# A change to a kernel

A Trainium2 kernel in Tile. Each change is traced through the code before it is run; then its result is given, and at the end why.

## The inputs

From the reference program:

~~~python
D_MODEL = 1024
BATCH = 1
SEQ = 512
DEPTH = 1
LN_EPS = 1e-5
RMS_EPS = 1e-6
GLA_HEADS = 4
GLA_DK = D_MODEL // 2
GLA_DV = D_MODEL
GLA_HK = GLA_DK // GLA_HEADS
GLA_HV = GLA_DV // GLA_HEADS
GLA_GATE_RANK = 16
GLA_TAU = 16.0
GLA_CHUNK = 64
MLA_HEADS = 8
MLA_Q_RANK = 384
MLA_KV_RANK = 256
MLA_NOPE = 128
MLA_ROPE = 64
MLA_V = 128
MLA_QK = MLA_NOPE + MLA_ROPE
ROPE_THETA = 10000.0
Q_BLOCK = 128
D_FF = 4 * D_MODEL
N_BRANCH = 2
DEEPNORM_ALPHA = (2.0 * DEPTH) ** 0.25
DEEPNORM_BETA = (8.0 * DEPTH) ** -0.25
IN_SPLITS = (GLA_DK, GLA_DK, GLA_DV, GLA_DV, GLA_GATE_RANK, MLA_Q_RANK, MLA_KV_RANK + MLA_ROPE, N_BRANCH * D_MODEL)
D_IN = sum(IN_SPLITS)
kernel_name = 'hybrid_gla_mla_deepnorm_block'
~~~

The reference program's inputs, by name, type and shape:

~~~text
x: float32 [1, 512, 1024]
positions: int32 [1, 512]
ln_in_g: float32 [1024]
ln_in_b: float32 [1024]
w_in: float32 [1, 1024, 5840]
w_gla_a2: float32 [1, 16, 512]
b_gla_a2: float32 [1, 512]
gla_norm_g: float32 [1, 1024]
w_o_gla: float32 [1, 1024, 1024]
q_a_norm_g: float32 [1, 384]
w_q_b: float32 [1, 384, 1536]
kv_a_norm_g: float32 [1, 256]
w_kv_b: float32 [1, 256, 2048]
w_o_mla: float32 [1, 1024, 1024]
b_gate: float32 [1, 2048]
w_out: float32 [1, 1024, 1024]
ln1_g: float32 [1, 1024]
ln1_b: float32 [1, 1024]
w_ff1: float32 [1, 1024, 4096]
w_ff2: float32 [1, 4096, 1024]
ln2_g: float32 [1, 1024]
ln2_b: float32 [1, 1024]
~~~

## The kernel

This version passes the check below. Parts that the changes do not touch are left out, as marked.

~~~python
import math
from contextlib import ExitStack
import numpy as np
import concourse.bass as bass
import concourse.tile as tile
from concourse import mybir
from concourse._compat import with_exitstack
F32 = mybir.dt.float32
F32R = mybir.dt.float32r
BF = mybir.dt.bfloat16
I32 = mybir.dt.int32
U8 = mybir.dt.uint8
AF = mybir.ActivationFunctionType
ALU = mybir.AluOpType
AX = mybir.AxisListType
P = 128
T = 512
D = 1024
NT = T // P
NK = D // P
LN_EPS = 1e-5
RMS_EPS = 1e-6
GH = 4
HV = 256
MH = 8
QR = 384
KVR = 256
NOPE = 128
ROPE = 64
HQ = NOPE + ROPE
DFF = 4 * D
ALPHA = 2.0 ** 0.25
C_Q, C_K, C_V, C_R, C_A, C_G = 0, 512, 1024, 2048, 3072, 3792
LAT = 720
LQ = 16
LKV = 400
LKR = 656
MAGIC = 12582912.0
# ... lines 39 to 41 left out
PI_F = float(np.nextafter(np.float32(math.pi), np.float32(0.0)))
LEVELS = (1, 2, 4, 8, 16, 32, 64)
PACK_A = P + 2 * NK
PACK_B = 3 + 2 + NK + GH + 2 * NK + 2 * NK + P + 32
@with_exitstack
def tile_hybrid_block(ctx: ExitStack, tc: tile.TileContext, I, out, dbg=None):
    nc = tc.nc
    dbg = dbg or {}
    consts = ctx.enter_context(tc.tile_pool(name="consts", bufs=1))
    pa = ctx.enter_context(tc.tile_pool(name="pa", bufs=32))
    pb = ctx.enter_context(tc.tile_pool(name="pb", bufs=22))
    sm = ctx.enter_context(tc.tile_pool(name="sm", bufs=4))
    pm = ctx.enter_context(tc.tile_pool(name="pm", bufs=4, space=bass.MemoryType.PSUM))
    px = ctx.enter_context(tc.tile_pool(name="px", bufs=4, space=bass.MemoryType.PSUM))
    pd = ctx.enter_context(tc.tile_pool(name="pd", bufs=1, space=bass.MemoryType.DRAM))
    uid = [0]
    def nm(s):
        uid[0] += 1
        return f"{s}_{uid[0]}"
    TAG_C = ('h0', 'qn', 'PT1', 'res', 'bc', 'T1', 'T2')
    TAG_W = {'wraw': 3, 'whi': 2, 'wlo': 2}
    def A(shape, dt=F32, n="a"):
        tag, bufs = ("C", 8) if n in TAG_C else (n, TAG_W[n]) if n in TAG_W else ("A", 24)
        return pa.tile(shape, dt, tag=tag, bufs=bufs, name=nm(n))
    def B(shape, dt=F32, n="b"):
        return pb.tile(shape, dt, tag="B", name=nm(n))
    def S(shape, dt=F32, n="s"):
        return sm.tile(shape, dt, tag=n, name=nm(n))
    def DR(shape, n):
        n = nm(n)
        return pd.tile(shape, F32, tag=n, name=n)
    def MM(n="mm"):
        return pm.tile([P, T], F32, tag="mm", name=nm(n))
    def PX(shape=(P, T), dt=F32, n="px"):
        return px.tile(list(shape), dt, tag="px", name=nm(n))
    def f(ap):
        return ap.bitcast(F32)
# ... lines 79 to 83 left out
    mm = nc.tensor.matmul
    def bcast_row(name):
        t = A([P, D], F32, "bc")
        src = I[name]
        nc.scalar.dma_start(t, bass.AP(tensor=src.tensor, offset=src.offset, ap=[[0, P], [1, D]]))
        return t
    def split(src, hi, lo, scale=None):
        if scale is None:
            act(hi, src, AF.Copy)
            return vtt(lo, src, f(hi), op=ALU.subtract)
        else:
            act(hi, src, AF.Copy, scale=scale)
            return stt(lo, src, scale, f(hi), op0=ALU.mult, op1=ALU.subtract)
    ca = consts.tile([P, PACK_A], F32, name="ca")
    nc.scalar.dma_start(ca, I["c_pack_a"])
    xt = []
    def load_x(*tts):
        for tt in tts:
            t = A([P, D], F32, "x")
            for c in (slice(0, T), slice(T, D)) if tt == 0 else (slice(0, D),):
                nc.sync.dma_start(t[:, c], I["x"][tt * P:(tt + 1) * P, c])
            xt.append(t)
# ... lines 106 to 109 left out
    mhalf = consts.tile([P, 8], F32, name="mhalf")
    nc.vector.memset(mhalf, -0.5)
    identr = consts.tile([P, P], F32R, name="identr")
    identb = consts.tile([P, P], BF, name="identb")
    negb = consts.tile([P, P], BF, name="negb")
    stream = []
    st = {"dma": 0, "spl": 0, "gates": ()}
    DMA_AHEAD, SPLIT_AHEAD = 2, 1
    later = {}
    def plan(name, c0, n, k_lo=0, k_hi=None, heads=None, res=False, per=2):
        w = I[name]
        K = w.shape[0] // P
        k_hi = K if k_hi is None else k_hi
        idx = []
        for k0 in range(k_lo, k_hi, per):
            nk = min(per, k_hi - k0)
            if heads is None:
                src = w.rearrange("(k p) n -> p k n", p=P)
                dmas = [(slice(0, nk), src[:, k0:k0 + nk, c0:c0 + n], None)]
            else:
                hw, h0, nh = heads
                src = w.rearrange("(k p) (h c) -> p k h c", p=P, c=hw)
                cw = n // nh
                dmas = [(kk, src[:, k0 + kk, h0:h0 + nh, c0:c0 + cw], cw) for kk in range(nk)]
            idx.append(len(stream))
            stream.append({"dmas": dmas, "nk": nk, "n": n, "res": res})
        return {"idx": idx, "nk": k_hi - k_lo, "per": per}
# ... lines 137 to 149 left out
    def pump(i):
        fetch(i + 1 + DMA_AHEAD)
        while st["spl"] < min(len(stream), i + 2 + SPLIT_AHEAD):
# ... lines 153 to 167 left out
            if "post2" in e:
                later[st["spl"] + 2] = lambda p=e["post2"], r=raw: p(r)
            later.pop(st["spl"], lambda: None)()
            st["spl"] += 1
    def weights(pl, k):
        per = pl["per"]
        i = pl["idx"][k // per]
        pump(i)
        hi, lo = stream[i]["w"]
        return hi[:, k % per, :], lo[:, k % per, :]
    active = []
    def spawn(g):
        active.append(g)
        return g
    def step(g):
        try:
            next(g)
        except StopIteration:
            active.remove(g)
    WID = [2]
    def tick(width):
        for g in list(active[:width or WID[0]]):
            step(g)
    def finish(*gs):
        while any(g in active for g in gs):
            for g in list(active):
                if g in gs:
                    step(g)
    def part(x, i, c):
        return x[i][:, c] if isinstance(x, tuple) else x[:, i, c]
    def gemm_fm(pl, xs, n, evac, width=None, toks=slice(0, T), accs=None, guard=None):
        na = n // P
        accs = accs or [MM() for _ in range(na)]
        for k in range(pl["nk"]):
            hi, lo = weights(pl, k)
            xh, xl = part(xs[k], 0, toks), part(xs[k], 1, toks)
            first, last = k == 0, k == pl["nk"] - 1
            for a in range(na):
                c = slice(a * P, (a + 1) * P)
                o = accs[a][:, toks]
                mm(o, hi[:, c], xh, start=first, stop=False)
                mm(o, hi[:, c], xl, start=False, stop=False)
                mm(o, lo[:, c], xh, start=False, stop=last)
            if not last:
                tick(width)
        if guard:
            guard()
        if evac is not None:
            for a in range(na):
                evac(a, accs[a])
                if a == na // 2 - 1:
                    pump(pl["idx"][-1] + 1)
        tick(width)
        return accs
    def gemm_tm(pls, xs, n, evac, width=None, tts=range(NT), guard=None, ks=None, accs=None, new=None, fine=False):
        accs = {} if accs is None else accs
        share = n <= 256 and len(pls) == 1 and len(tts) == NT
        nk = pls[0]["nk"]
        for k in ks or range(nk):
            ws = [weights(pl, k) for pl in pls]
            first, last = k == 0, k == nk - 1
            for tt in tts:
                c = slice(tt * P, (tt + 1) * P)
                xh, xl = xs[k][:, 0, c], xs[k][:, 1, c]
                for j, (hi, lo) in enumerate(ws):
                    if first:
                        if share and tt % 2:
                            accs[tt, j] = accs[tt - 1, j][:, 256:]
                        else:
                            accs[tt, j] = (new or MM)()
                    o = accs[tt, j][:, :n]
                    opens = first and not (share and tt % 2)
                    mm(o, xh, hi[:, :n], start=opens, stop=False, skip_group_check=share)
                    mm(o, xh, lo[:, :n], start=False, stop=False, skip_group_check=share)
                    mm(o, xl, hi[:, :n], start=False, stop=last, skip_group_check=share)
                if fine:
                    tick(width)
            if not last and not fine:
                tick(width)
        if evac is None:
            return accs
        if guard:
            guard()
        todo = [(tt, j) for tt in tts for j in range(len(pls))]
        for i, (tt, j) in enumerate(todo):
            evac(tt, j, accs[tt, j])
            if i == len(todo) // 2 - 1:
                pump(pls[-1]["idx"][-1] + 1)
        tick(width)
    HOMES = "wwrawarawawawa"
    half = LAT // 2
    PL = {}
    for i in range(2):
        PL["lat", i] = plan("w_in", C_A + i * half, half, res=True)
    PL["q"] = plan("w_in", C_Q, T)
    PL["k"] = plan("w_in", C_K, T)
    for hp in range(2):
        PL["v", hp] = plan("w_in", C_V + hp * T, T)
        PL["r", hp] = plan("w_in", C_R + hp * T, T)
    def plan_qr(g):
        PL["qr", g] = plan("w_q_b", NOPE, 4 * ROPE, heads=(HQ, 4 * g, 4))
    for mb in range(2):
        PL["g", 0, mb] = plan("w_in", C_G + mb * T, T)
    WQ = {}
    HOME = {"w": ("whi", "wlo"), "r": ("wraw", "wraw"), "a": ("xh", "xl")}
    FMO = (("11", 0), ("21", 1), ("t1", 2), ("22", 5), ("t2", 3), ("t3", 6), ("t4", 4))
    HELD = (("21", "f1"),)
    UNITS = {"g1": ("w_in", C_G + D), "f1": ("w_ff1", 3 * D)}
    def plan_src(key, seq, homes):
        PL[key] = []
        for n, op in enumerate(seq):
            PL[key].append(len(stream))
            stream.append({"src": lambda q=(key, op): WQ[q], "nk": 2, "n": T, "res": False, "ahead": 2,
                           "home": homes[n % len(homes)]})
    def u_src(key, i, j, g):
        name, c0 = UNITS[key]
        src = I[name].rearrange("(k p) n -> p k n", p=P)
        c0 += j * T + g * 256
        return src[:, i:8:2, c0:c0 + 256]
    def u_sum(key, a, to, g, x, new=None):
        src = WQ[key, (a, g)]
        t = WQ[key, (to, g)] = src if new is None else new
        with tc.issue_after(st["lo"].ins):
            vtt(t, src, x, op=ALU.add)
    def plan_unit(key, ops=[op for op, _ in FMO]):
        for op in ops:
            for g in range(2):
                PL[key, op, g] = len(stream)
                e = {"nk": 4, "n": 256, "res": False}
                if op[0] != "t" and (op, key) not in HELD:
                    e["dmas"] = [(slice(0, 4), u_src(key, int(op[0]) - 1, int(op[1]) - 1, g), None)]
                else:
                    e["src"] = lambda q=(key, (op, g)): WQ[q]
                if op == "22":
                    e["post"] = lambda raw, q=(key, "t1", "t2", g): u_sum(*q, raw)
                    if key == "f1":
                        e["post2"] = lambda raw, q=(key, "12", "t3", g): u_sum(*q, raw)
                elif op == "t2":
                    e["post2" if key == "f1" else "post"] = lambda raw, q=(key, "t2", "t4", g): u_sum(*q, WQ[q[0], ("21", q[3])])
                stream.append(e)
    plan_unit("g1")
    plan_qr(0)
    PL["yg", 0] = plan("w_o_gla", 0, T)
    def plan_pair(pr):
        PL["qn", pr] = plan("w_q_b", 0, 2 * P, heads=(HQ, 2 * pr, 2))
        PL["kn", pr] = plan("w_kv_b", 0, 2 * P, heads=(2 * P, 2 * pr, 2))
        PL["mv", pr] = plan("w_kv_b", P, 2 * P, heads=(2 * P, 2 * pr, 2))
    plan_pair(0)
    plan_qr(1)
    PL["yg", 1] = plan("w_o_gla", T, T)
    plan_pair(1)
    plan_pair(2)
    plan_pair(3)
    for mb in range(2):
        PL["ym", mb] = plan("w_o_mla", mb * T, T)
    def plan_zip(key, specs):
        pls = [{"idx": [], "nk": 8, "per": 2} for _ in specs]
        for k0 in range(0, 8, 2):
            for j, (name, c0, kb, res) in enumerate(specs):
                pls[j]["idx"] += plan(name, c0, T, kb + k0, kb + k0 + 2, res=res)["idx"]
        PL[key] = pls
    plan_zip("out", [("w_out", 0, 0, True), ("w_out", T, 0, True)])
    FC = 4
    F1 = [((0, 4), (4, 2), (6, 2))] + [tuple((b, 2) for b in range(0, 8, 2))] * 2 + [()]
    WIN = (("11", 0, 0), ("21", 0, 1), ("11", 1, 0), ("21", 1, 1), ("T1", 0, 2), ("T1", 1, 2), ("T2", 0, 3), ("T2", 1, 3),
           ("T4", 0, 4), ("T4", 1, 4), ("22", 0, 5), ("22", 1, 5), ("T3", 0, 6), ("T3", 1, 6))
    fb = 0
    for ci in range(FC):
        nb = 8
        for b, w in F1[ci]:
            PL["f1", ci, b] = plan("w_ff1", (fb + b) * P, w * P, res=(ci == 0 and b == 0), per=8 // w)
        if ci < FC - 1:
            plan_src(("f2", ci), [(op, hf) for op, hf, _ in WIN], HOMES)
        else:
            plan_unit("f1")
            plan_zip("f2last", [("w_ff2", 0, fb, True), ("w_ff2", T, fb, True)])
        fb += nb
    def ln_rows(src, dst, mv, on_act=False):
        bst = S([P, 2, 6], F32, "bst")
        for j in range(2):
            nc.vector.bn_stats(bst[:, j, :], src[:, j * T:(j + 1) * T])
        nc.vector.bn_aggr(mv, bst)
        vts(mv[:, 1:2], mv[:, 1:2], LN_EPS, None, op0=ALU.add)
        gtt(mv[:, 1:2], mv[:, 1:2], mhalf[:, 0:1], op=ALU.pow)
        if on_act:
            nmr = S([P, 1], F32, "nmr")
            end = stt(nmr, mv[:, 0:1], -1.0, mv[:, 1:2], op0=ALU.mult, op1=ALU.mult)
            for j in range(2):
                c = slice(j * T, (j + 1) * T)
                act(dst[:, c], src[:, c], AF.Identity, scale=mv[:, 1:2], bias=nmr)
            return end
        else:
            vts(dst, src, mv[:, 0:1], mv[:, 1:2], op0=ALU.subtract, op1=ALU.mult)
    def ln_transpose(rows, g, b, outs, hf, alt=False, n="h0"):
        tk = slice(hf * 256, (hf + 1) * 256)
        for k in range(NK):
            if len(outs) <= k:
                outs.append(A([P, 2, T], F32R, n) if n == "h0" else (B([P, T], F32R, n), B([P, T], F32R, n)))
            p = MM() if alt and k in (4, 5) else PX()
            for i in range(2):
                nc.tensor.transpose(p[:, i * P:(i + 1) * P], rows[2 * hf + i][:, k * P:(k + 1) * P], ident)
            tmp = B([P, 256], F32, "lnt")
            hi, lo = part(outs[k], 0, tk), part(outs[k], 1, tk)
            ha = act(hi, p[:, :256], AF.Identity, scale=g[:, k:k + 1], bias=b[:, k:k + 1])
            if alt and k % 2:
                act(tmp, p[:, :256], AF.Identity, scale=g[:, k:k + 1], bias=b[:, k:k + 1])
            else:
                vts(tmp, p[:, :256], g[:, k:k + 1], b[:, k:k + 1], op0=ALU.mult, op1=ALU.add)
            hd = vtt(lo, tmp, f(hi), op=ALU.subtract)
            if n == "h1":
                st["ln"] = (ha, hd)
            yield hd
    mvin = consts.tile([P, NT, 2], F32, name="mvin")
    hT = []
    def ln_in0():
        end = ln_rows(xt[0], xt[0], mvin[:, 0, :], on_act=True)
        with tc.issue_after(end.ins):
            ln_rows(xt[1], xt[1], mvin[:, 1, :])
        yield from ln_transpose(xt, g_in, b_in, hT, 0, alt=True)
# ... lines 387 to 390 left out
    cb = consts.tile([P, PACK_B], F32, name="cb")
# ... lines 392 to 394 left out
    posi = consts.tile([P, NT], I32, name="posi")
    nc.scalar.dma_start(posi, I["positions"].rearrange("(t p) -> p t", p=P))
    lmask = consts.tile([P, len(LEVELS), 64], U8, name="lmask")
# ... lines 398 to 403 left out
    hbg = consts.tile([P, 2 * NK], F32, name="hbg")
    cs2 = consts.tile([P, NT, ROPE], F32, name="cs2")
    sn2 = consts.tile([P, NT, ROPE], F32, name="sn2")
    def prep():
# ... lines 408 to 411 left out
        posf = consts.tile([P, NT], F32, name="posf")
# ... lines 413 to 437 left out
    def rope(src, cs, sn, dst, tmp, tmp2):
        vtt(tmp, src, cs, op=ALU.mult)
        vtt(tmp2[..., 0:32], src[..., 32:64], sn[..., 0:32], op=ALU.mult)
        vtt(tmp2[..., 32:64], src[..., 0:32], sn[..., 32:64], op=ALU.mult)
        gtt(dst, tmp, tmp2, op=ALU.add)
    lat = [None] * NT
    def ev_lat(i):
        def e(a, j, ps):
            if lat[a] is None:
                lat[a] = A([P, LAT], F32, "lat")
            if (a + i) % 2 == 0:
                nc.vector.tensor_copy(lat[a][:, i * half:(i + 1) * half], ps[:, :half])
            else:
                act(lat[a][:, i * half:(i + 1) * half], ps[:, :half], AF.Copy)
        return e
    QK = [None] * GH
    def ev_q(a, ps):
        QK[a] = A([P, 2, T], F32, "qk")
        act(QK[a][:, 1, :], ps, AF.Copy, scale=P ** -0.5)
    def ev_k(a, ps):
        nc.vector.tensor_copy(QK[a][:, 0, :], ps)
    qlT, ckT, qld, ckd, GL, KKs = [], [], [], [], [], []
    aT = B([80, T], F32R, "aT")
    wa = B([80, T], F32R, "wa")
    def rms_T(c0, n, g, outs, rest):
# ... lines 463 to 474 left out
        for k in range(n // P):
# ... lines 476 to 479 left out
            o = A([P, 2, T], F32R, "latT")
            split(p, o[:, 0, :], o[:, 1, :], scale=g[:, k:k + 1])
            outs.append(o)
            rest.append(DR([P, 2, T], "latd"))
# ... lines 484 to 495 left out
        at = B([16, T], F32, "at")
# ... lines 497 to 522 left out
    def latents2():
        yield from rms_T(LQ, QR, qag, qlT, qld)
        qlT.clear()
        yield from rms_T(LKV, KVR, kvg, ckT, ckd)
        ckT.clear()
        kr = B([P, NT, ROPE], F32, "kr")
        kt1 = B([P, NT, ROPE], F32, "kt1")
# ... lines 530 to 540 left out
        KK = A([P, 2, T], F32R, "KK")
# ... lines 542 to 550 left out
        KKs.append(KK)
    def lr(t2, s):
        v = t2[:, 0, :]
        return bass.AP(tensor=v.tensor, offset=v.offset, ap=[v.ap[0], [2 * s, T // (2 * s)], [T + s, 2], [1, s]])
    def pairs(v, s):
        return v.rearrange("p (n two s) -> p n two s", two=2, s=s)
    Vh = [None] * GH
    Rg = [None] * GH
    ogT = [None] * NK
    def proj_v(hp, guard=None):
        hs = (2 * hp, 2 * hp + 1)
        def e(a, j, ps):
            for i, h in enumerate(hs):
                if Vh[h] is None:
                    Vh[h] = (A([P, NT, HV], F32R, "vh"), A([P, NT, HV], F32R, "vl"))
                split(ps[:, i * HV:(i + 1) * HV], Vh[h][0][:, a, :], Vh[h][1][:, a, :])
        gemm_tm([PL["v", hp]], hT, T, e, guard=guard)
    def proj_r(hp):
        hs = (2 * hp, 2 * hp + 1)
        def e(a, j, ps):
            th = B([P, T], F32, "th")
            act(th, ps, AF.Tanh, scale=0.5)
            for i, h in enumerate(hs):
                if Rg[h] is None:
                    Rg[h] = A([P, NT, HV], F32, "rg")
                stt(Rg[h][:, a, :], th[:, i * HV:(i + 1) * HV], 1.0, ps[:, i * HV:(i + 1) * HV],
                    op0=ALU.add, op1=ALU.mult)
        gemm_tm([PL["r", hp]], hT, T, e)
    SS = [None] * GH
    def rows(s):
        return P - s if s >= 32 else P
    def gla_levels(h):
# ... lines 583 to 587 left out
        SD = B([P, NT, P], F32, "SD")
        SDf = SD.rearrange("p t i -> p (t i)")
        s128 = s256 = None
        def advance(s):
            Rv, Pv = pairs(rp[:, 0, :], s), pairs(rp[:, 1, :], s)
            n = T // (2 * s)
            gtt(Rv[:, :, 0, :], Rv[:, :, 0, :], Pv[:, :, 1, s - 1:s].to_broadcast([P, n, s]), op=ALU.add)
            gtt(Pv[:, :, 1, :], Pv[:, :, 1, :], Pv[:, :, 0, s - 1:s].to_broadcast([P, n, s]), op=ALU.add)
        def vec(s):
            E = B([P, T], F32, "E")
            act(pairs(E, s), lr(rp, s), AF.Exp, scale=1.0 / 16.0)
            M = B([P, T], F32, "M")
            vtt(pairs(M, s), pairs(E, s), lr(qk, s), op=ALU.mult)
            if s < 256:
                advance(s)
            return M
        def take(s, p):
# ... lines 605 to 612 left out
            elif s == 128:
                s128 = B([P, 2, 2, P], F32R, "s128")
                split(p[:, :256].rearrange("p (a b) -> p a b", b=P), s128[:, 0], s128[:, 1])
            else:
                s256 = A([P, 2, 2, 2 * P], F32R, "s256")
                split(p.rearrange("p (a b) -> p a b", b=256), s256[:, 0], s256[:, 1])
        q1 = B([P, NT, 64], F32, "q1")
        act(q1, pairs(rp[:, 1, :], 1)[:, :, 1, :], AF.Exp, scale=1.0 / 16.0)
        xs = [B([P, 2, 192], F32, "x1") for _ in range(2)]
        for i in range(2):
            t2 = slice(2 * i * P, 2 * (i + 1) * P)
            act(xs[i][:, :, :P], qk[:, 1, t2].rearrange("p (t i) -> p t i", i=P), AF.Copy)
            vtt(xs[i][:, :, P:], q1[:, 2 * i:2 * i + 2, :],
                qk[:, 1, t2].rearrange("p (t n two) -> p t n two", t=2, two=2)[:, :, :, 1], op=ALU.mult)
        advance(1)
        yield
        px1 = []
        for i in range(2):
            p = PX()
            for t in range(2):
                c = slice((2 * i + t) * P, (2 * i + t + 1) * P)
                mm(p[:, t * 192:(t + 1) * 192], qk[:, 0, c], xs[i][:, t, :], start=True, stop=True)
            px1.append(p)
        s = 2
        M = vec(2)
# ... lines 638 to 645 left out
        while s < T:
            p = PX()
            if s <= 64:
                for tt in range(NT):
                    c = slice(tt * P, (tt + 1) * P)
                    mm(p[:rows(s), tt * 64:(tt + 1) * 64].rearrange("p (n s) -> p n s", s=s),
                       M[:, tt * P:tt * P + rows(s)], pairs(M[:, c], s)[:, :, 1, :], start=True, stop=True)
# ... lines 653 to 663 left out
            if s < T:
                M = vec(s)
# ... lines 666 to 672 left out
    def gla_out(h):
        while SS[h] is None or Vh[h] is None or Rg[h] is None:
            yield
        sd, s128, s256 = SS[h]
        def blk(j, i, w):
            if i == j:
                return sd[:, w, i, :]
            if j // 2 == i // 2:
                return s128[:, w, j // 2, :]
            return s256[:, w, j, (i - 2) * P:(i - 1) * P]
        vh, vl = Vh[h]
        ss = S([P, NT], F32, "gss")
        ps = []
        for i in range(NT):
            if i % 2 == 0:
                ps.append(PX())
            o = ps[i // 2][:, (i % 2) * HV:(i % 2 + 1) * HV]
            for j in range(i + 1):
                mm(o, blk(j, i, 0), vh[:, j, :], start=j == 0, stop=False)
                mm(o, blk(j, i, 0), vl[:, j, :], start=False, stop=False)
                mm(o, blk(j, i, 1), vh[:, j, :], start=False, stop=j == i)
            sq = B([P, HV], F32, "osq")
            act(sq, o, AF.Square, accum_out=ss[:, i:i + 1])
            if i >= 1:
                yield
        vts(ss, ss, 4.0 / HV, 4.0 * RMS_EPS, op0=ALU.mult, op1=ALU.add)
        rs = S([P, NT], F32, "grs")
        gtt(rs, ss, mhalf[:, :NT], op=ALU.pow)
        yield
        og = [B([P, 2, HV], F32, "og") for _ in range(2)]
        for i in range(NT):
            o = ps[i // 2][:, (i % 2) * HV:(i % 2 + 1) * HV]
            stt(og[i // 2][:, i % 2, :], o, rs[:, i:i + 1], Rg[h][:, i, :], op0=ALU.mult, op1=ALU.mult)
        yield
        for kk in range(2):
            k = 2 * h + kk
            p = PX()
            for tt in range(NT):
                nc.tensor.transpose(p[:, tt * P:(tt + 1) * P], og[tt // 2][:, tt % 2, kk * P:(kk + 1) * P], ident)
            yield
            o = A([P, 2, T], F32R, "ogT")
            split(p, o[:, 0, :], o[:, 1, :], scale=glg[:, k:k + 1])
            ogT[k] = o
    omT = [None] * MH
    STAG = 3
    QS = [None] * MH
    scale = HQ ** -0.5
    def mla_qr(g):
        qst = []
        def ev_qr(a, j, ps):
            src = ps[:, :4 * ROPE].rearrange("p (h c) -> p h c", c=ROPE)
            csb = cs2[:, a, None, :].to_broadcast([P, 4, ROPE])
            snb = sn2[:, a, None, :].to_broadcast([P, 4, ROPE])
            if a == 0:
                pump(PL["qr", g]["idx"][-1] + 1)
            t1 = B([P, 4, ROPE], F32, "rt1")
            t2 = B([P, 4, ROPE], F32, "rt2")
            with tc.issue_after(st["lo"].ins):
                rope(src, csb, snb, t1, t1, t2)
            q2 = B([P, 4, 2, ROPE], F32R, "q2")
            split(t1, q2[:, :, 0, :], q2[:, :, 1, :], scale=scale)
            qst.append(q2)
        gemm_tm([PL["qr", g]], qlT, 4 * ROPE, ev_qr)
        def tr():
            for h in range(4):
                p = PX(dt=F32R)
                for tt in range(NT):
                    nc.tensor.transpose(p[:, tt * P:(tt + 1) * P], qst[tt][:, h].rearrange("p a b -> p (a b)"), identr)
                yield
                q = B([P, T], F32R, "QS")
                act(q, f(p), AF.Copy)
                QS[4 * g + h] = q
        return spawn(tr())
    def mla_pair(pr):
        vt = [None] * NT
        qn = [None] * 2
        kn = [None] * 2
        def ev_v(a, j, ps):
            t = B([P, 2, 256], F32R, "mv")
            split(ps[:, :256], t[:, 0, :], t[:, 1, :])
            vt[a] = t
        def ev_n(dst, sc):
            def e(a, ps):
                dst[a] = A([P, 2, T], F32R, "qn")
                split(ps, dst[a][:, 0, :], dst[a][:, 1, :], scale=sc)
            return e
        gemm_fm(PL["qn", pr], qlT, 256, ev_n(qn, scale))
        gemm_fm(PL["kn", pr], ckT, 256, ev_n(kn, None))
        return ([spawn(mla_head(2 * pr + a, a, qn[a], kn[a], vt)) for a in range(2)],
                lambda guard=None: gemm_tm([PL["mv", pr]], ckT, 256, ev_v, guard=guard))
    def mla_head(h, hl, qn, kn, vt):
        for _ in range((0 if h == MH - 1 else STAG) * hl):
            yield
        KK, qs = KKs[0], QS[h]
        Ps = []
        P02 = B([P, T], F32, "P02")
        for i in range(NT):
            n = P * (i + 1)
            nn = max(n, 2 * P)
            c = slice(i * P, (i + 1) * P)
            p = PX()
            o = p[:, :nn]
            mm(o, qn[:, 0, c], kn[:, 0, :nn], start=True, stop=False)
            mm(o, qn[:, 0, c], kn[:, 1, :nn], start=False, stop=False)
            mm(o, qn[:, 1, c], kn[:, 0, :nn], start=False, stop=False)
            mm(o, qs[:, c], KK[:, 0, :nn], start=False, stop=False)
            mm(o, qs[:, c], KK[:, 1, :nn], start=False, stop=False)
            mm(p[:, c], identb, negb, start=False, stop=True)
            mx = S([P, 1], F32, "mx")
            nc.vector.tensor_reduce(mx, p[:, :n], axis=AX.X, op=ALU.max, negate=True)
            Pm = P02[:, :P] if i == 0 else P02[:, P:] if i == 2 else B([P, T], F32, "Pm")
            sme = S([P, 1], F32, "sme")
            act(Pm[:, :n], p[:, :n], AF.Exp, bias=mx, accum_out=sme)
            nc.vector.reciprocal(sme, sme)
            vts(Pm[:, :n], Pm[:, :n], sme, None, op0=ALU.mult)
            Ps.append(Pm)
            if i != 0:
                yield
        PT = [A([P, 2, T], F32R, "PT0"), A([P, 2, T], F32R, "PT1"), B([P, 2, 256], F32R, "PT2")]
        plan_t = ([(i, 0, i) for i in range(4)], [(i - 1, 1, i) for i in range(1, 4)] + [(3, 3, 3)],
                  [(i - 2, 2, i) for i in range(2, 4)])
        for b, (pl, pt) in enumerate(zip(plan_t, PT)):
            n = len(pl) * P
            p = PX()
            for cc, j, i in pl:
                nc.tensor.transpose(p[:, cc * P:(cc + 1) * P], Ps[i][:, j * P:(j + 1) * P], ident)
            split(p[:, :n], pt[:, 0, :], pt[:, 1, :])
            if b != 1:
                yield
        PT0, PT1, PT2 = PT
        while vt[NT - 1] is None:
            yield
        o = PX()
        for j in range(NT):
            c = slice(hl * P, (hl + 1) * P)
            vh, vl = vt[j][:, 0, c], vt[j][:, 1, c]
            if j == 0:
                ph, pl, od = PT0[:, 0, :], PT0[:, 1, :], o
            elif j == 1:
                ph, pl, od = PT1[:, 0, :384], PT1[:, 1, :384], o[:, 128:]
            elif j == 2:
                ph, pl, od = PT2[:, 0, :], PT2[:, 1, :], o[:, 256:]
            else:
                ph, pl, od = PT1[:, 0, 384:], PT1[:, 1, 384:], o[:, 384:]
            mm(od, vh, ph, start=j == 0, stop=False)
            mm(od, vh, pl, start=False, stop=False)
            mm(od, vl, ph, start=False, stop=j == NT - 1)
        yield
        om = A([P, 2, T], F32R, "omT")
        st["om"] = split(o, om[:, 0, :], om[:, 1, :])
        omT[h] = om
    def ln_in1():
        for i in range(4):
            if i == 0:
                load_x(2)
            if i == 2:
                load_x(3)
            yield
        with tc.issue_after(last_in.ins):
            for tt in (2, 3):
                ln_rows(xt[tt], xt[tt], mvin[:, tt, :])
        yield
        yield from ln_transpose(xt, g_in, b_in, hT, 1, alt=False)
    t_ln1 = spawn(ln_in1())
    t_prep = None
    for hf in range(2):
        if hf == 1:
            finish(t_ln1)
            t_prep = spawn(prep())
        for i in range(2):
            gemm_tm([PL["lat", i]], hT, half, ev_lat(i), tts=(2 * hf, 2 * hf + 1))
    t_lat = spawn(latents())
    gemm_fm(PL["q"], hT, T, ev_q)
    t_lat2 = spawn(latents2())
    gemm_fm(PL["k"], hT, T, ev_k)
    finish(t_prep, t_lat)
    lv = [False] * GH
    def lane_levels():
        for h in range(GH):
            yield from gla_levels(h)
            lv[h] = True
    def lane_out():
        for h in range(GH):
            yield from gla_out(h)
    t_lv, t_out = spawn(lane_levels()), spawn(lane_out())
    def levels_upto(h):
        while not lv[h]:
            step(t_lv)
    WID[0] = 3
    proj_v(0)
    proj_r(0)
    finish(t_lat2)
    proj_v(1, lambda: levels_upto(1))
    proj_r(1)
    t_gla = [t_lv, t_out]
    def op_sums(srcs, new, ops):
        for p in range(4):
            raw = A([P, 2, T], F32, "hraw")
            for i in range(2):
                h = srcs[2 * p + i]
                vtt(raw[:, i], f(part(h, 0, slice(0, T))), f(part(h, 1, slice(0, T))), op=ALU.add)
            yield
            a11, a12, a21, a22 = raw[:, 0, :256], raw[:, 1, :256], raw[:, 0, 256:], raw[:, 1, 256:]
            X = A([P, 4, 256], F32, "hx")
            vtt(X[:, 0], a21, a22, op=ALU.subtract)
            vtt(X[:, 1], X[:, 0], a11, op=ALU.subtract)
# ... lines 879 to 881 left out
            o = {0: (0, 0), 1: (1, 0), 4: (1, 1)}
            o = {ph: tuple(part(srcs[2 * p + i], w, slice(256 * h, 256 * h + 256)) for w in range(2))
                 for ph, (i, h) in o.items()}
            xs = new()
            for i in range(2):
                xh, xl = xs[i]
                split(X[:, 2 * i:2 * i + 2], xh, xl)
                o[(2, 5)[i]], o[(3, 6)[i]] = (xh[:, 0], xl[:, 0]), (xh[:, 1], xl[:, 1])
            yield
            ops.append(o)
    def u_load(key, op, dma=nc.sync.dma_start):
        for g in range(2):
            t = WQ[key, (op, g)] = A([P, 4, 256], F32, "wq")
            dma(t, u_src(key, *{"21": (1, 0)}.get(op, (0, 1)), g))
            if op[0] == "t":
                nc.gpsimd.dma_start(t, u_src(key, *{"t1": (0, 0), "t3": (1, 1)}[op], g), accum_op=ALU.add)
    def unit(key, ops, evac, after=None, pb=None):
        bank, e1, e5, u2 = {}, {}, {}, {}
        def prod(op):
            ph = dict(FMO)[op]
            opens = ph in (0, 2, 1)
            for g in range(2):
# ... lines 904 to 909 left out
                for k in range(4):
# ... lines 911 to 913 left out
                    for a in range(2):
                        c = slice(a * P, (a + 1) * P)
                        oa = o[:, a * 256:(a + 1) * 256]
                        mm(oa, hi[:, k, c], xh, start=opens and k == 0 and a == 0, stop=False, skip_group_check=True)
# ... lines 918 to 934 left out
                    evac(1, 0, g, u2[g], True)
                elif ph == 6:
                    vtt(e5[g], e5[g], o, op=ALU.subtract)
                    evac(1, 1, g, e5[g], True)
                elif ph == 4:
                    evac(0, 1, g, o, False)
            if after:
                after(op)
        return prod
    def gemm_unit(key, ops, evac, after=None):
        prod = unit(key, ops, evac, after)
        for op, _ in FMO:
            prod(op)
    gt = [None] * NK
    def gate(br, m, ps, tk):
        if gt[m] is None:
            gt[m] = A([P, 2, T], F32, "gt")
        act(gt[m][:, br, tk], ps, AF.Tanh, scale=0.5, bias=hbg[:, br * NK + m:br * NK + m + 1])
    def ev_gate(j, i, g, ps, _):
        for a in range(2):
            gate(1, 4 * j + 2 * g + a, ps[:, a * 256:(a + 1) * 256], slice(256 * i, 256 * i + 256))
    hops = []
    def h_sums():
        yield from op_sums(hT,
                           lambda: [[B([P, 2, 256], F32R, "sh") for _ in range(2)] for _ in range(2)], hops)
    t_h = spawn(h_sums())
    u_load("g1", "t1")
    for mb in range(2):
        gemm_fm(PL["g", 0, mb], hT, T, lambda a, ps: gate(0, 4 * mb + a, ps, slice(0, T)))
    finish(*t_gla)
    def after(op):
        if op == "11":
            u_load("g1", "t3")
            u_load("g1", "21")
        if op in ("t2", "t4"):
            for outs, rest in {"t2": ((qlT, qld),), "t4": ((ckT, ckd),)}[op]:
                for d in rest:
                    outs.append(A([P, 2, T], F32R, "latT"))
                    nc.sync.dma_start(f(outs[-1]), d)
    gemm_unit("g1", hops, ev_gate, after)
    hT = hops = None
    def y_gla(mb):
        def ev_y(a, ps):
            g = gt[mb * 4 + a]
            stt(g[:, 0, :], g[:, 0, :], 1.0, ps, op0=ALU.add, op1=ALU.mult)
        gemm_fm(PL["yg", mb], ogT, T, ev_y)
    mT = []
    def y_mla(mb, guard=None):
        def ev_y2(a, ps):
            g = gt[mb * 4 + a]
            stt(g[:, 1, :], g[:, 1, :], 1.0, ps, op0=ALU.add, op1=ALU.mult)
            vtt(g[:, 0, :], g[:, 0, :], g[:, 1, :], op=ALU.add)
            m = A([P, 2, T], F32R, "mT")
            st["om"] = split(g[:, 0, :], m[:, 0, :], m[:, 1, :], scale=0.5)
            mT.append(m)
        gemm_fm(PL["ym", mb], omT_lazy, T, ev_y2, guard=guard)
    class Lazy:
        def __getitem__(self, h):
            while omT[h] is None:
                tick(2)
            return omT[h]
    omT_lazy = Lazy()
    mla_qr(0)
    WID[0] = 2
    y_gla(0)
    WID[0] = 4
    t0, mv = mla_pair(0)
    mv()
    mla_qr(1)
    y_gla(1)
    t1, mv = mla_pair(1)
    mv(lambda: finish(*t0))
    t2, mv = mla_pair(2)
    mv(lambda: finish(*t1))
    t3, mv = mla_pair(3)
    mv(lambda: finish(*t2))
    y_mla(0)
    res = []
    def residual():
        for tt in range(NT):
            t = A([P, D], F32, "res")
            nc.sync.dma_start(t, I["x"][tt * P:(tt + 1) * P, :])
            res.append(t)
            yield
        bg, bb = bcast_row("ln_in_g"), bcast_row("ln_in_b")
        yield
        act(bg, bg, AF.Copy, scale=ALPHA)
        act(bb, bb, AF.Copy, scale=ALPHA)
        yield
        while len(mT) < NK:
            yield
        for tt in range(NT):
            t = res[tt]
            with tc.issue_after(st["om"].ins):
                stt(t, t, mvin[:, tt, 0:1], bg, op0=ALU.subtract, op1=ALU.mult)
                stt(t, t, mvin[:, tt, 1:2], bb, op0=ALU.mult, op1=ALU.add)
            yield
    def ev_res(a, j, ps):
        vtt(res[a][:, j * T:(j + 1) * T], ps, res[a][:, j * T:(j + 1) * T], op=ALU.add)
    acc01 = {}
    t_res = spawn(residual())
    def out_early():
        gemm_tm(PL["out"], mT, T, None, tts=(0, 1), ks=range(4), accs=acc01, new=PX)
    y_mla(1, out_early)
    h1T = []
    def ln1(hf):
        for tt in (2 * hf, 2 * hf + 1):
            mv = S([P, 2], F32, "mv")
            ln_rows(res[tt], res[tt], mv)
        yield
        for k, _ in enumerate(ln_transpose(res, ln1g, ln1b, h1T, hf, n="h1")):
            if k % 2:
                yield
    gemm_tm(PL["out"], mT, T, ev_res, tts=(0, 1), ks=range(4, NK), accs=acc01)
    finish(t_res)
    t_ln = spawn(ln1(0))
    gemm_tm(PL["out"], mT, T, ev_res, tts=(2, 3), fine=True)
    finish(t_ln)
    st["gates"] = st["ln"]
    t_ln = spawn(ln1(1))
    accs = gemm_fm(PL["f1", 0, 0], h1T, T, None, toks=slice(0, 256))
    finish(t_ln)
    def residual1():
        bg, bb = bcast_row("ln1_g"), bcast_row("ln1_b")
        yield
        with tc.issue_after(st["ln"][1].ins):
            vts(bg, bg, ALPHA, None, op0=ALU.mult)
            vts(bb, bb, ALPHA, None, op0=ALU.mult)
            vtt(res[0], res[0], bg, op=ALU.mult)
        yield
        for tt in range(NT):
            if tt:
                vtt(res[tt], res[tt], bg, op=ALU.mult)
            vtt(res[tt], res[tt], bb, op=ALU.add)
            yield
    def ln2(tt, bst=None, end=None):
        mv = S([P, 2], F32, "mv")
        r = res[tt]
        if bst is None:
            bst = S([P, 2, 6], F32, "bst")
            for j in range(2):
                nc.vector.bn_stats(bst[:, j, :], r[:, j * T:(j + 1) * T])
        nc.vector.bn_aggr(mv, bst)
        vts(mv[:, 1:2], mv[:, 1:2], LN_EPS, None, op0=ALU.add)
        gtt(mv[:, 1:2], mv[:, 1:2], mhalf[:, 0:1], op=ALU.pow)
        w = T if end is None else D - 256
        for src, c in ((r[:, :w], slice(0, w)), (r[:, w:] if end is None else end, slice(w, D))):
            stt(r[:, c], src, mv[:, 0:1], bg[:, c], op0=ALU.subtract, op1=ALU.mult)
        for j in range(2):
            c = slice(j * T, (j + 1) * T)
            stt(r[:, c], r[:, c], mv[:, 1:2], bb[:, c], op0=ALU.mult, op1=ALU.add)
            nc.sync.dma_start(out[tt * P:(tt + 1) * P, c], r[:, c])
        yield
    def win_load(ci):
        w2 = I["w_ff2"].rearrange("(k p) n -> p k n", p=P)
        for op, i, j in (("12", 0, 1), ("11", 0, 0), ("22", 1, 1), ("21", 1, 0)):
            for hf in range(2):
                t = A([P, 2, T], F32, "wq")
                k0 = 8 * ci + 4 * hf + i
                nc.gpsimd.dma_start(t, w2[:, k0:k0 + 3:2, j * T:(j + 1) * T])
                WQ[("f2", ci), (op, hf)] = t
    def win_sums(ci):
        def held(*a, **kw):
            with ExitStack() as gates:
                if "ev" in st:
                    gates.enter_context(tc.issue_after(st["ev"].ins))
                vtt(*a, **kw)
        for hf in range(2):
            q12 = WQ.pop((("f2", ci), ("12", hf)))
            t1 = WQ[("f2", ci), ("T1", hf)] = A([P, 2, T], F32, "T1")
            held(t1, q12, WQ[("f2", ci), ("11", hf)], op=ALU.subtract)
            yield
            held(q12, WQ[("f2", ci), ("22", hf)], q12, op=ALU.subtract)
            WQ[("f2", ci), ("T3", hf)] = q12
            yield
            t2 = WQ[("f2", ci), ("T2", hf)] = A([P, 2, T], F32, "T2")
            held(t2, q12, WQ[("f2", ci), ("11", hf)], op=ALU.add)
            yield
    def win_hid(R, ops):
        a11, a12, a21, a22 = R[:, 0, :256], R[:, 1, :256], R[:, 0, 256:], R[:, 1, 256:]
        X = A([P, 4, 256], F32, "hx")
# ... lines 1116 to 1121 left out
        xh, xl = A([P, 4, 256], F32R, "xh"), A([P, 4, 256], F32R, "xl")
        split(X, xh, xl)
        yield
        t = B([P, 2, 256], F32R, "a22")
        split(a22, t[:, 0], t[:, 1])
        ops[2], ops[3], ops[5], ops[6] = [(xh[:, i], xl[:, i]) for i in range(4)]
        ops[4] = (t[:, 0], t[:, 1])
        yield
    def win_f2(ci, hid):
        bank = {}
        for n, (op, hf, ph) in enumerate(WIN):
# ... lines 1133 to 1135 left out
            for pp in range(2):
                for t in range(2):
                    key = ({3: 0, 6: 0, 5: 2}.get(ph, ph), t)
                    opens = key not in bank
                    if opens:
                        bank[key] = (PX if key[0] < 2 else MM)()
                    o, c = bank[key], slice(t * P, (t + 1) * P)
                    while ph not in hid[2 * hf + pp]:
                        tick(4)
# ... lines 1145 to 1149 left out
            if n in (5, 6):
                t2, q21 = WT.pop((ci, n - 5))
                vtt(t2, t2, q21, op=ALU.subtract)
                WQ[("f2", ci), ("T4", n - 5)] = t2
            if hf == 1:
                for t in range(2):
# ... lines 1156 to 1167 left out
            if ci == FC - 2 and n == U0:
                t_h1.append(spawn(h1_sums()))
            if ci == FC - 2 and n == U2:
                fetch(PL["f1", "22", 0] + 1)
            if ci == FC - 2 and n == U1:
                u_load("f1", "t1")
            if ci == FC - 2 and n == U3:
                u_load("f1", "21")
    class Halves:
        def __init__(self, ts, j, g, a):
            self.ts, self.j, self.g, self.a = ts, j, g, a
        def __getitem__(self, ix):
            _, w, c = ix
            i, t0 = divmod(c.start, 256)
            while (self.j, i, self.g) not in self.ts:
                tick(4)
            return self.ts[self.j, i, self.g][:, w, self.a, t0:t0 + P]
    hops, t_h1 = [], []
    def h1_new():
        t = [A([P, 2, 2, 256], F32R, "sh1") for _ in range(2)]
        return [(x[:, 0], x[:, 1]) for x in t]
    def h1_sums():
        yield from op_sums(h1T, h1_new, hops)
    WT = {}
    U0, U1, U2, U3 = 10, 9, 9, 11
    for ci in range(FC):
# ... lines 1194 to 1198 left out
        def ev_h(a, ps):
# ... lines 1200 to 1204 left out
            R = ops["R"]
            act(R[:, a % 2, :], r, AF.Square)
            if a % 2:
                h1 = A([P, 2, 2, 256], F32R, "h1p")
                split(R[:, :, :256], h1[:, 0], h1[:, 1])
                ops[0], ops[1] = [(h1[:, 0, i], h1[:, 1, i]) for i in range(2)]
                spawn(win_hid(R, ops))
        for b, w in F1[ci]:
            if ci == 0 and b == 0:
                gemm_fm(PL["f1", ci, b], h1T, T, ev_h, toks=slice(256, T), accs=accs)
                t_r1 = spawn(residual1())
            else:
                gemm_fm(PL["f1", ci, b], h1T, w * P, ev_h, width=2)
            if win and b == 0:
                t_ws = spawn(win_sums(ci))
        if ci == 0:
            finish(t_r1)
        if win:
            finish(t_ws)
            for hf in range(2):
                WT[ci, hf] = (WQ[("f2", ci), ("T2", hf)], WQ[("f2", ci), ("21", hf)])
            win_f2(ci, hid)
        else:
            hts = {}
            def ev_u(j, i, g, ps, sb):
                def later():
                    for _ in range(1 + 4 * i):
                        yield
                    r = ps if sb else B([P, T], F32, "relu")
                    act(r, ps, AF.Relu)
                    hh = A([P, 2, 2, 256], F32R, "hid0")
                    act(r, r, AF.Square)
                    act(hh[:, 0], r.rearrange("p (a c) -> p a c", a=2), AF.Copy)
                    yield
                    vtt(hh[:, 1], r.rearrange("p (a c) -> p a c", a=2), f(hh[:, 0]), op=ALU.subtract)
                    hts[j, i, g] = hh
                spawn(later())
            rows = []
            def after1(op):
                if op == "11":
                    u_load("f1", "12")
                if op == "t2":
                    rows.extend(bcast_row(n) for n in ("ln2_g", "ln2_b"))
            gemm_unit("f1", hops, ev_u, after1)
            bg, bb = rows
            hid = [Halves(hts, j, g, a) for j in range(2) for g in range(2) for a in range(2)]
            gemm_tm(PL["f2last"], hid, T, ev_res, tts=(0, 1))
            spawn(ln2(0))
            spawn(ln2(1))
            gemm_tm(PL["f2last"], hid, T, ev_res, tts=(2,))
            spawn(ln2(2))
            tt, r, bst = 3, res[3], S([P, 4, 6], F32, "bst4")
            end = PX()[:, :256]
            with tc.issue_after(st["ins"].ins):
                act(end, r[:, D - 256:], AF.Copy)
            for c0, n in ((0, T), (T, 256), (T + 256, 256)):
                last = c0 > T
                acc = end if last else MM()[:, :n]
                ws = slice(c0 % T, c0 % T + n)
                for k in range(nb):
                    hi, lo = weights(PL["f2last"][c0 // T], k)
# ... lines 1266 to 1273 left out
                for j in range(n // 256):
                    nc.vector.bn_stats(bst[:, c0 // 256 + j, :], acc[:, j * 256:(j + 1) * 256])
            finish(spawn(ln2(3, bst, end)))
_FLAT = {
    'x': (T, D), 'positions': (T,), 'ln_in_g': (D,), 'ln_in_b': (D,), 'w_in': (D, 5840), 'w_gla_a2': (16, 512),
    'w_o_gla': (D, D), 'w_q_b': (QR, MH * HQ), 'w_kv_b': (KVR, MH * 256), 'w_o_mla': (D, D), 'w_out': (D, D),
    'ln1_g': (D,), 'ln1_b': (D,), 'w_ff1': (D, DFF), 'w_ff2': (DFF, D), 'ln2_g': (D,), 'ln2_b': (D,),
}
def _host(inputs):
    arrays = {n: np.ascontiguousarray(np.asarray(inputs[n]).reshape(s)) for n, s in _FLAT.items()}
    def cols(name):
        return np.asarray(inputs[name]).reshape(-1, P).T
# ... lines 1286 to 1300 left out
def kernel(**inputs):
# ... lines 1302 to 1306 left out
    for name, a in _host(inputs).items():
        arrays[f"in_{name}_dram"] = a
        aps[name] = nc.dram_tensor(f"in_{name}_dram", a.shape, mybir.dt.from_np(a.dtype), kind="ExternalInput").ap()
    o = nc.dram_tensor("out_0_dram", (T, D), F32, kind="ExternalOutput").ap()
# ... lines 1311 to 1315 left out
~~~

## The check

Each version is built for the chip and then run in the instruction-level simulator with its race detector on. The run must end, and the outputs must be finite and agree with the reference within bounds. A version can fail by a data race, a semaphore race, a deadlock, NaN or inf, wrong values, a read of memory that it has not written, or a refusal by the build. The simulator fills memory that was never written with NaN and refuses most reads of bytes that still belong to an earlier tile. Tile gives a tile its slot at its first write; tiles of one tag take their slots in the order in which the code first writes them, while other ready work may be reordered; a deadlock over slots is found when the kernel is built.

## Change 1, to the kernel above

~~~diff
--- before.py
+++ after.py
@@ -311,7 +311,8 @@
     def plan_pair(pr):
         PL["qn", pr] = plan("w_q_b", 0, 2 * P, heads=(HQ, 2 * pr, 2))
         PL["kn", pr] = plan("w_kv_b", 0, 2 * P, heads=(2 * P, 2 * pr, 2))
-        PL["mv", pr] = plan("w_kv_b", P, 2 * P, heads=(2 * P, 2 * pr, 2))
+        if pr % 2 == 0:
+            PL["mv", pr // 2] = plan("w_kv_b", P, 4 * P, heads=(2 * P, 2 * pr, 4))
     plan_pair(0)
     plan_qr(1)
     PL["yg", 1] = plan("w_o_gla", T, T)
@@ -743,13 +744,16 @@
                 act(q, f(p), AF.Copy)
                 QS[4 * g + h] = q
         return spawn(tr())
+    VT = {}
     def mla_pair(pr):
-        vt = [None] * NT
+        if pr % 2 == 0:
+            VT[pr // 2] = [None] * NT
+        vt = VT[pr // 2]
         qn = [None] * 2
         kn = [None] * 2
         def ev_v(a, j, ps):
-            t = B([P, 2, 256], F32R, "mv")
-            split(ps[:, :256], t[:, 0, :], t[:, 1, :])
+            t = (B([P, T], F32R, "mv"), B([P, T], F32R, "mv"))
+            split(ps, *t)
             vt[a] = t
         def ev_n(dst, sc):
             def e(a, ps):
@@ -758,9 +762,9 @@
             return e
         gemm_fm(PL["qn", pr], qlT, 256, ev_n(qn, scale))
         gemm_fm(PL["kn", pr], ckT, 256, ev_n(kn, None))
-        return ([spawn(mla_head(2 * pr + a, a, qn[a], kn[a], vt)) for a in range(2)],
-                lambda guard=None: gemm_tm([PL["mv", pr]], ckT, 256, ev_v, guard=guard))
-    def mla_head(h, hl, qn, kn, vt):
+        return ([spawn(mla_head(2 * pr + a, a, qn[a], kn[a], vt, pr % 2)) for a in range(2)],
+                lambda guard=None: gemm_tm([PL["mv", pr // 2]], ckT, T, ev_v, guard=guard))
+    def mla_head(h, hl, qn, kn, vt, odd):
         for _ in range((0 if h == MH - 1 else STAG) * hl):
             yield
         KK, qs = KKs[0], QS[h]
@@ -804,8 +808,8 @@
             yield
         o = PX()
         for j in range(NT):
-            c = slice(hl * P, (hl + 1) * P)
-            vh, vl = vt[j][:, 0, c], vt[j][:, 1, c]
+            c = slice((2 * odd + hl) * P, (2 * odd + hl + 1) * P)
+            vh, vl = vt[j][0][:, c], vt[j][1][:, c]
             if j == 0:
                 ph, pl, od = PT0[:, 0, :], PT0[:, 1, :], o
             elif j == 1:
@@ -1002,12 +1006,12 @@
     mv()
     mla_qr(1)
     y_gla(1)
-    t1, mv = mla_pair(1)
-    mv(lambda: finish(*t0))
+    t1, _ = mla_pair(1)
+    finish(*t0)
     t2, mv = mla_pair(2)
     mv(lambda: finish(*t1))
-    t3, mv = mla_pair(3)
-    mv(lambda: finish(*t2))
+    t3, _ = mla_pair(3)
+    finish(*t2)
     y_mla(0)
     res = []
     def residual():
~~~

### Trace

1. Hunks in order.
 - `plan_pair`: `PL["mv", pr // 2]` is planned only for even `pr`, n = 512, four heads. The weight stream gets two entries fewer.
 - `VT`: one `vt` list per two pairs. `ev_v` now writes two `B([P, T])` tiles per token tile (tag "B", 22 slots) from a full PSUM bank.
 - Return of `mla_pair`: the V product runs at n = T, so it uses tag "mm" (4 banks); `mla_head` gains `odd`.
 - `mla_head`: V columns become `(2 * odd + hl) * P`, hi and lo from a tuple.
 - Driver: pairs 1 and 3 drop `mv`; `finish(*t0)` and `finish(*t2)` stand alone.

2. Weight columns. `heads=(2 * P, 2 * pr, 4)` gives hw = 256, nh = 4, cw = 512 // 4 = 128, so the source is `src[:, kk, 2pr:2pr+4, 128:256]`: the V half of heads 0-3 (pr = 0) or 4-7 (pr = 2). Is each head reading its own columns? Head 0: 0:128. Head 3 (pr = 1, a = 1): (2+1)*128 = 384:512, the fourth head. Head 4: pr = 2, odd = 0, 0:128 of `VT[1]`. Head 7: 384:512. All agree. K = 256/128 = 2 with per = 2 gives one entry [P, 2, 512], a size already used by `plan("w_in", C_V ...)`.

3. Is the stream still consumed in planned order? Planned: qn0, kn0, mv0, qr1, yg1, qn1, kn1, qn2, kn2, mv1, qn3, kn3, ym. Consumed: pair 0 and `mv()`, `mla_qr(1)`, `y_gla(1)`, pair 1 without mv, pair 2 then `mv(...)`, pair 3, `y_mla(0)`. These are the same. The bodies of `fetch` and `pump` are partly left out; the printed index handling is relative to `i`, and no printed line depends on the two missing entries.

4. PSUM. `share = n <= 256 and ...` is now False, so each tt takes its own `MM()`: four banks of four, each opened by `start=opens` on its own first matmul and closed by its last. The N = 512 fp32 output is exactly one 2 KiB bank, within the limit that the Trainium skill's PSUM page gives. Could `guard` need a fifth? `finish(*t1)` runs `mla_head`, which takes only `PX()`. The previous users, the `qn` and `kn` accumulators, are read by `ev_n` before the V product starts. No bank is missing.

5. Operands. `split(ps, *t)` is an ACT copy PSUM to SBUF F32R, then a DVE subtract with a single PSUM input and an SBUF one. That is legal by the PSUM page, which allows at most one PSUM tensor input. `f(hi)` on a whole tile is also formed in `split(X, xh, xl)`. The stationary operand `vt[j][0][:, c]` is [128, 128], contiguous.

6. Tag "B": do eight long-lived V tiles exhaust the 22 slots? Tiles of the tag are first written in code order, so live tiles at each point of the code decide. At `mla_qr(0)` earlier B tiles have had their printed uses; four q2 tiles exist. During `y_gla(0)`, `tr` runs five steps: QS0-3 written, q2 dead. Live = 4.
 - `mv()`, tick 1 (after k = 0): H0 writes P02 and the Pm of i = 1; H1 is in its three-yield delay. Evacuation: +8. Live 4+2+8 = 14. Tick 2: H0 does i = 2, in P02.
 - `mla_qr(1)`, nk = 3, tick 3: H0 does i = 3, a third P tile; QS0 has its last read. Tick 4: H0 does b = 0; H1 starts with two tiles. Live: QS 3, V 8, H0 3, H1 2 = 16.
 - `ev_qr`, a = 0: t1, t2 make 18; t2 is last read by the final add in `rope`, before q2 is written, so 18 again; afterwards 17. For a = 3: 16 + three q2 + t1 + t2 = 21, then t2 goes and q2 comes, 21.
 The peak is 21 of 22, so this place fits by one slot.

7. Following on. Tick 5: H0 transposes b = 1 and 2, its P tiles die before PT2 is written: QS 3 + V 8 + 1 + 2 + q2 4 = 18. Tick 6 (`y_gla(1)`, k = 0): PT2 dead, H1 third P tile, QS1 dead: 2+8+3+4 = 17. Tick 7: QS4 written, 18. Ticks 8 to 10: 17, 13, 14. The heads of pair 0 have then ended, so `finish(*t0)` is a no-op.

8. Pair 2 with H2, H3 alive. Its qn product ticks three times, kn twice: H2 has reached step 5, H3 step 2. Live B about 5 QS + 8 + 1 + 2 = 16. The V product's k = 0 tick gives 4 + 8 + 3 + 2 = 17. Are `VT[0]` tiles still live when `VT[1]` is written? `guard()` precedes the `evac` loop in `gemm_tm`, and the guard is `finish(*t1)`, so all reads of `VT[0]` come first. After it: 4 QS + 2 + 8 = 14.

9. Tag "C" (8 slots: qn, kn, PT1), since pair 1 now starts two ticks later relative to pair 2. Pair 1 holds 4. Evacuating qn2 after two ticks: 6. The third tick passes H2's i = 3, freeing its qn and kn: 4. Evacuating kn2: 6. Next tick, H2's PT1: 7. Then H3's i = 3 and H2's output product bring it to 4. In pair 3, H4 has done i = 3 before qn3 is written, so the count reaches about 6. The limit of 8 holds.

10. Tag "A" (24). Ticks up to `y_gla(1)` are unchanged, as nk = 2 in both versions of mv0. Later: gt 8, qlT 3, ckT 2, KK 1, growing omT and at most two PT0, e.g. 14 + 6 + 2 = 22. In `y_mla(0)`: gt 8 + omT 8 + the first mT = 17, and no more after it, since each gt has its last read before the next mT is written, with KK, qlT and ckT dead.

11. Can a head wait for ever on `while vt[NT - 1] is None`? H2 and H3 see `VT[0]`, already filled. H4, H5 see `VT[1]`, filled by pair 2's `mv`; nothing calls `finish` on t2 before that. H6, H7 start in `y_mla(0)`: six ticks by k = 5, then `Lazy.__getitem__` ticks once more until the seventh step sets omT[6]; omT[7] comes in the same tick, because head 7 has no delay. QS4-7 were written in `y_gla(1)`, before `qs = QS[h]` runs for heads 4-7.

12. Weighing. Indices, order, banks and legality close. The riskiest new access is the first write of the last q2 in `mla_qr(1)` with eight V tiles held. It is closed by the count of 21 against `bufs=22`, helped by t2's last read inside `rope`. The second is the overwrite of `VT[0]` slots, closed by `guard()` before `evac`. What remains open is only the unseen part of `pump` and a hidden B tile living into this phase. The forecast is that the version passes.

Verdict before the run: it passes the check (chance of passing: 87 in 100).

### Result

The version passed the check.

## Why change 1 passed

A near version deadlocked:

~~~text
DeadlockException: Deadlock detected!
Tile mv_662_3500 (needed by I-3501, InstActivation from kernel.py::92) is waiting for a slot of tag 'A' of pool 'pa' (bufs=24); all of that tag's slots are held by KK_203_1085, gt_463_2365, gt_464_2367, gt_468_2375, gt_469_2377, gt_516_2617, gt_517_2619, gt_521_2627, gt_522_2629, latT_566_2979, latT_567_2981, latT_568_2983, latT_579_3112, latT_580_3114, mv_657_3488, mv_658_3491, ogT_318_1670, ogT_328_1710, ogT_376_1957, ogT_381_1989, ogT_460_2342, ogT_473_2391, ogT_526_2642, ogT_528_2650.
[cut]
~~~

From that version to this one:

~~~diff
--- before.py
+++ after.py
@@ -753,6 +753,6 @@
         kn = [None] * 2
         def ev_v(a, j, ps):
-            t = A([P, 2, T], F32R, "mv")
-            split(ps, t[:, 0, :], t[:, 1, :])
+            t = (B([P, T], F32R, "mv"), B([P, T], F32R, "mv"))
+            split(ps, *t)
             vt[a] = t
         def ev_n(dst, sc):
@@ -810,5 +810,5 @@
         for j in range(NT):
             c = slice((2 * odd + hl) * P, (2 * odd + hl + 1) * P)
-            vh, vl = vt[j][:, 0, c], vt[j][:, 1, c]
+            vh, vl = vt[j][0][:, c], vt[j][1][:, c]
             if j == 0:
                 ph, pl, od = PT0[:, 0, :], PT0[:, 1, :], o
~~~

Change 1 widens V to 512 columns for two pairs, and the tight place is where those values are stored from the first `mv()` through `mla_qr(1)`. The line that keeps it right is `t = (B([P, T], F32R, "mv"), B([P, T], F32R, "mv"))`.

The near version allocated `A([P, 2, T], F32R, "mv")`. Its message lists the 24 holders of tag 'A': KK 1, `gt` 8, `latT` 5, `ogT` 8 and `mv` 2. The first 22 cannot leave yet. `ogT` waits for `y_gla(1)`, which follows `mv()` in the code; `gt`, `latT` and KK are read later still. Four V tiles would need 26 slots, so the third `mv`, first written by the ACT copy in `split`, waits for ever.

Moving V to tag "B" leaves 22 of 24 in "A", or 23 once head 0 writes PT0. In "B" the recount peaks in `ev_qr` at a = 3: three QS, eight V, three P tiles of head 0, two of head 1, three q2, t1 and t2, which is 21 of `bufs=22`. These occupancy counts are hand counts; the pass shows only that no slot deadlock arose.

The rule comes from the task's statement of the check and from the message: a tile takes its slot at first write, in code order within a tag.

On a chip. No chip run of this version is shown, and a pass in the simulator leaves that open.

The trace in hindsight. Step 6 decided it; its 14, 16, 18 and 21 recount correctly, and steps 7 and 8 agree.

Step 9 says of tag "C" in pair 3 "the count reaches about 6". It reaches 5: two tiles of head 5, two of qn3, then head 4's PT1.

Step 10 gives "14 + 6 + 2 = 22" as its example but leaves out the tighter moment, 14 + 8 `ogT` + head 0's PT0 = 23, in `mla_qr(1)`. The near version did not get that far: it stopped in the first `mv()`, before PT0, where 22 holders and two V tiles filled the tag. The example itself is a state that is not reached: `qlT` has its last read in pair 3's qn product and `ckT` in its kn product, before head 4 writes the fifth `omT`.

Step 3 rested partly on left-out bodies of `fetch` and `pump`, and step 12 left `pump` and a hidden B tile open. The pass settles these for the build and simulator.

To carry over. When a change makes tiles wider and longer-lived in a shared tag, count that tag's holders at the first write of each new tile and at every later first write while the new tiles live (here the last t1 and t2 of `ev_qr`), including tiles whose reader comes later in the code, such as `ogT` before `y_gla(1)`.
